# A change to a kernel

A Trainium2 kernel in Tile. Each change is traced through the code before it is run; then its result is given, and at the end why.

## The inputs

From the reference program:

~~~python
D_MODEL = 1024
BATCH = 1
SEQ = 2048
DEPTH = 1
HEAD_DIM = D_MODEL // 16
ATTN_HEADS = 6
ATTN_WIDTH = ATTN_HEADS * HEAD_DIM
ATTN_PATTERNS = ((128, 1), (512, 4), (2048, 16))
HEADS_PER_PATTERN = ATTN_HEADS // len(ATTN_PATTERNS)
CONV_GROUPS = 4
CONV_WIDTH = CONV_GROUPS * HEAD_DIM
CONV_TAPS = 31
LRU_HEADS = 6
LRU_WIDTH = LRU_HEADS * HEAD_DIM
LRU_CONV_TAPS = 4
LRU_C = 8.0
MIX_WIDTH = ATTN_WIDTH + CONV_WIDTH + LRU_WIDTH
D_FF = 4 * D_MODEL
RMS_EPS = 1e-6
LN_EPS = 1e-5
Q0 = 0
K0 = Q0 + ATTN_WIDTH
V0 = K0 + ATTN_WIDTH
CA0 = V0 + ATTN_WIDTH
CG0 = CA0 + CONV_WIDTH
LG0 = CG0 + CONV_WIDTH
LX0 = LG0 + LRU_WIDTH
IN_COLS = LX0 + LRU_WIDTH
kernel_name = "hymba_style_conv_dilattn_rglru_block"
_drawn_inputs = setup_inputs
def setup_inputs(seed: int = 0) -> dict:
    key = jax.random.key(seed)
    ks = jax.random.split(key, 20)
    n = jax.random.normal
    f32 = jnp.float32
    x = n(ks[0], (BATCH, SEQ, D_MODEL), f32)
    norm1_g = 1.0 + 0.02 * n(ks[1], (DEPTH, D_MODEL), f32)
    w_in = n(ks[2], (DEPTH, D_MODEL, IN_COLS), f32) * D_MODEL ** -0.5
    conv_dw_w = n(ks[3], (DEPTH, CONV_TAPS, CONV_WIDTH), f32) * CONV_TAPS ** -0.5
    conv_dw_b = 0.02 * n(ks[4], (DEPTH, CONV_WIDTH), f32)
    conv_ln_g = 1.0 + 0.02 * n(ks[5], (DEPTH, CONV_WIDTH), f32)
    conv_ln_b = 0.02 * n(ks[6], (DEPTH, CONV_WIDTH), f32)
    lru_conv_w = n(ks[7], (DEPTH, LRU_CONV_TAPS, LRU_WIDTH), f32) * LRU_CONV_TAPS ** -0.5
    lru_conv_b = 0.02 * n(ks[8], (DEPTH, LRU_WIDTH), f32)
    blk = LRU_WIDTH // LRU_HEADS
    lru_wa = n(ks[9], (DEPTH, LRU_HEADS, blk, blk), f32) * blk ** -0.5
    lru_ba = 0.02 * n(ks[10], (DEPTH, LRU_WIDTH), f32)
    lru_wx = n(ks[11], (DEPTH, LRU_HEADS, blk, blk), f32) * blk ** -0.5
    lru_bx = 0.02 * n(ks[12], (DEPTH, LRU_WIDTH), f32)
    a_c = jax.random.uniform(ks[13], (DEPTH, LRU_WIDTH), f32, 0.9, 0.999)
    a0 = a_c ** (1.0 / LRU_C)
    lru_lambda = jnp.log(a0) - jnp.log1p(-a0)
    w_out = n(ks[14], (DEPTH, MIX_WIDTH, D_MODEL), f32) * MIX_WIDTH ** -0.5
    norm2_g = 1.0 + 0.02 * n(ks[15], (DEPTH, D_MODEL), f32)
    w_up = n(ks[16], (DEPTH, D_MODEL, D_FF), f32) * D_MODEL ** -0.5
    w_down = n(ks[17], (DEPTH, D_FF, D_MODEL), f32) * D_FF ** -0.5
    final_g = 1.0 + 0.02 * n(ks[18], (D_MODEL,), f32)
    return {"x": x, "norm1_g": norm1_g, "w_in": w_in, "conv_dw_w": conv_dw_w, "conv_dw_b": conv_dw_b,
            "conv_ln_g": conv_ln_g, "conv_ln_b": conv_ln_b, "lru_conv_w": lru_conv_w, "lru_conv_b": lru_conv_b,
            "lru_wa": lru_wa, "lru_ba": lru_ba, "lru_wx": lru_wx, "lru_bx": lru_bx, "lru_lambda": lru_lambda,
            "w_out": w_out, "norm2_g": norm2_g, "w_up": w_up, "w_down": w_down, "final_g": final_g}
def setup_inputs(seed=0):
    import zlib
    import numpy as np
    out = dict(_drawn_inputs(seed))
    spreads = {}
    factors = {'norm1_g': 5.126,
     'conv_dw_b': 31.836,
     'conv_ln_g': 59.464,
     'conv_ln_b': 64.0,
     'lru_ba': 21.866,
     'lru_bx': 43.41,
     'norm2_g': 10.456,
     'final_g': 25.334,
     'lru_conv_b': 5.156}
    for name, (base, spread) in spreads.items():
        noise = np.random.default_rng([zlib.crc32(name.encode()), seed]).standard_normal(out[name].shape)
        drawn = base * np.exp(spread * noise) if base else spread * noise
        out[name] = __import__('jax').numpy.asarray(drawn.astype(out[name].dtype))
    for name, factor in factors.items():
        out[name] = (out[name] * factor).astype(out[name].dtype)
    return out
~~~

## The kernel

This version passes the check below.

~~~python
import numpy as np
import concourse.bass as bass
import concourse.tile as tile
from concourse import mybir
F32 = mybir.dt.float32
F32R = mybir.dt.float32r
AF = mybir.ActivationFunctionType
OP = mybir.AluOpType
PSUM = bass.MemoryType.PSUM
P = 128
D = 1024
S = 2048
HS = 1024
NB = 512
KT = D // P
F = 4096
HD = 64
CH = 4
TCKW = {"schedule_with_timeline_sim": False}
NCHUNK = F // P // CH
RMS_EPS = 1e-6
LN_EPS = 1e-5
TAPS = 31
LTAPS = 4
PATTERNS = ((128, 1), (512, 4), (2048, 16))
MASK = -1.0e30
LOW = -10_000_000
Q_T, K_T, V_T, CA_T, CG_T, LG_T, LX_T = 0, 3, 6, 9, 11, 13, 16
MIX_ORDER = [3, 4, 5, 6, 7, 0, 1, 2]
COLUMN_ORDER = [11, 9, 12, 10, 0, 3, 6, 1, 4, 7, 2, 5, 8, 16, 13, 17, 14, 18, 15]
VEC = {}
_n = 0
for _name, _w in (("norm1_g", KT), ("norm2_g", KT), ("final_g", KT), ("conv_dw_w", 2 * TAPS), ("conv_dw_b", 2),
                  ("conv_ln_g", 2), ("conv_ln_b", 2), ("lru_conv_w", 3 * LTAPS), ("lru_conv_b", 3),
                  ("lru_ba", 3), ("lru_bx", 3), ("lru_lambda", 3)):
    VEC[_name] = (_n, _w)
    _n += _w
VEC_N = _n
CONST_N = 6 * 256 + P
def shape_constants():
    c = np.zeros((P, CONST_N), np.float32)
    slopes = (2.0 ** (-8.0 * np.arange(1, 7) / 6)).astype(np.float32)
    i = np.arange(P)[:, None]
    j = np.arange(P)[None, :]
    for g, (window, dil) in enumerate(PATTERNS):
        if g < 2:
            prev, prev_ok = i + P - j, (i + P - j) <= window // dil
            own, own_ok = i - j, (i - j) >= 0
        else:
            same = (i // 64) == (j // 64)
            prev, prev_ok = 64 + (i % 64) - (j % 64), same
            own, own_ok = (i % 64) - (j % 64), same & ((i % 64) >= (j % 64))
        for h in range(2):
            s = slopes[2 * g + h]
            for n, (dist, ok) in enumerate(((prev, prev_ok), (own, own_ok))):
                bias = -s * (dil * dist).astype(np.float32)
                at = (2 * g + h) * 256 + n * P
                c[:, at:at + P] = np.where(ok, bias, np.float32(MASK))
    c[:, 6 * 256:] = np.eye(P, dtype=np.float32)
    return c
def body(tc, xt, w_in, w_out, w_up, w_down, vecs, lru_wa, lru_wx, consts, out):
    nc = tc.nc
    pools = []
    def pool(name, bufs, space=None):
        kw = {} if space is None else {"space": space}
        cm = tc.tile_pool(name=name, bufs=bufs, **kw)
        p = cm.__enter__()
        pools.append(cm)
        return p
    cst = pool("cst", 1)
    sp_ = pool("slots", 24)
    rp = pool("raw", 5)
    wp = pool("wsplit", 4)
    tp = pool("tmp", 3)
    rrp = pool("rows", 2)
    mp = pool("mix", 11)
    pm = pool("pmain", 4, PSUM)
    px = pool("pattn", 3, PSUM)
    pc = pool("pconv", 1, PSUM)
    head = pool("head", 1)
    def slot():
        return sp_.tile([P, HS], F32R, name="slot", tag="S")
    def acc_tile():
        return accp.tile([P, HS], F32, name="acc", tag="ACC")
    def z_tile():
        return head.tile([P, HS], F32, name="z", tag="Z", bufs=3)
    def wide_tile():
        return head.tile([P, HS + 32], F32, name="wide", tag="W", bufs=5)
    def work(h):
        return wide_tile() if h == 0 else mtile()
    def raw_tile():
        return rp.tile([P, NB], F32, name="raw", tag="RAW")
    def tmp_tile():
        return tp.tile([P, NB], F32, name="tmp", tag="T")
    def row_tile():
        return rrp.tile([P, HS], F32, name="row", tag="RR")
    def mtile():
        return mp.tile([P, 544], F32, name="m", tag="M")
    def main_bank():
        return pm.tile([P, NB], F32, name="mm", tag="mm")
    def mix_bank():
        return px.tile([P, NB], F32, name="mb", tag="mb")
    def conv_bank():
        return pc.tile([P, NB], F32, name="cb", tag="cb")
    def low():
        return tc.high_priority(offset=LOW)
    def first():
        return tc.high_priority()
    zscr = tc.dram_tile([9, P, S], F32, name="zscr")
    uscr = tc.dram_tile([2, P, S + 32], F32, name="uscr")
    lscr = tc.dram_tile([3, P, S + 32], F32, name="lscr")
    gscr = tc.dram_tile([3, P, S], F32, name="gscr")
    oscr = tc.dram_tile([3, P, S], F32, name="oscr")
    mscr = tc.dram_tile([8, P, S], F32, name="mscr")
    vec = cst.tile([P, VEC_N], F32, name="vec")
    nc.sync.dma_start(vec, vecs)
    con = cst.tile([P, CONST_N], F32, name="con")
    ident = con[:, 6 * 256:]
    ones_d = cst.tile([P, P], F32, name="ones_d")
    nc.gpsimd.memset(ones_d, 1.0 / D)
    ones_c = cst.tile([P, P], F32, name="ones_c")
    nc.gpsimd.memset(ones_c, 1.0 / 256)
    eps_r = cst.tile([P, 1], F32, name="eps_r")
    nc.gpsimd.memset(eps_r, RMS_EPS)
    eps_l = cst.tile([P, 1], F32, name="eps_l")
    nc.gpsimd.memset(eps_l, LN_EPS)
    wab = cst.tile([P, 6 * P], F32, name="wab")
    splus = cst.tile([P, 16], F32, name="splus")
    mcol = [cst.tile([P, 48], F32, name=f"mcol{h}") for h in range(2)]
    ncol = [cst.tile([P, 48], F32, name=f"ncol{h}") for h in range(2)]
    lcol = [cst.tile([P, 48], F32, name=f"lcol{h}") for h in range(2)]
    def v(name, i=0, n=1):
        at = VEC[name][0] + i
        return vec[:, at:at + n]
    def setup():
        nc.sync.dma_start(con, consts)
        nc.gpsimd.memset(wab, 0.0)
        for m, w in enumerate((lru_wa, lru_wx)):
            for t in range(3):
                for j in range(2):
                    at = (m * 3 + t) * P + j * HD
                    nc.sync.dma_start(wab[j * HD:(j + 1) * HD, at:at + HD], w[2 * t + j])
        zero = cst.tile([P, 32], F32, name="zero")
        nc.gpsimd.memset(zero, 0.0)
        for t in range(2):
            nc.sync.dma_start(uscr[t][:, 0:32], zero)
        for t in range(3):
            nc.sync.dma_start(lscr[t][:, 0:32], zero)
        lam = v("lru_lambda", 0, 3)
        w = [splus[:, 3 * i:3 * i + 3] for i in range(5)]
        nc.scalar.activation(w[0], lam, AF.Abs)
        nc.scalar.activation(w[0], w[0], AF.Exp, scale=-1.0)
        nc.vector.tensor_scalar(w[1], w[0], 2.0, None, op0=OP.add)
        nc.vector.reciprocal(w[1], w[1])
        nc.vector.tensor_tensor(w[0], w[0], w[1], OP.mult)
        nc.vector.tensor_tensor(w[1], w[0], w[0], OP.mult)
        nc.vector.memset(w[2], 1.0 / 19)
        for n in range(17, 0, -2):
            nc.vector.tensor_tensor(w[2], w[2], w[1], OP.mult)
            nc.vector.tensor_scalar(w[2], w[2], 1.0 / n, None, op0=OP.add)
        nc.vector.scalar_tensor_tensor(w[2], w[2], 2.0, w[0], op0=OP.mult, op1=OP.mult)
        nc.vector.tensor_scalar(w[3], lam, -1.0, 0.0, op0=OP.mult, op1=OP.max)
        nc.vector.tensor_add(w[2], w[2], w[3])
        nc.vector.tensor_scalar(w[3], w[2], 8.0, None, op0=OP.mult)
        nc.vector.tensor_scalar(w[4], w[2], -8.0, None, op0=OP.mult)
    def split(raw, h, l, scale=None):
        if scale is None:
            nc.scalar.copy(h, raw)
            nc.vector.tensor_sub(l, raw, h.bitcast(F32))
        else:
            nc.scalar.activation(h, raw, AF.Copy, scale=scale)
            nc.vector.scalar_tensor_tensor(l, raw, scale, h.bitcast(F32), op0=OP.mult, op1=OP.subtract)
    def load_w(src):
        raw = raw_tile()
        nc.sync.dma_start(raw, src)
        h = wp.tile([P, NB], F32R, name="wh", tag="WH")
        l = wp.tile([P, NB], F32R, name="wl", tag="WL")
        split(raw, h, l)
        return h, l
    def products(banks, w, n, a, first_, last_):
        wh, wl = w
        ah, al = a
        sl = slice(n * P, (n + 1) * P)
        for b, bank in enumerate(banks):
            cols = slice(b * NB, (b + 1) * NB)
            nc.tensor.matmul(bank, wh[:, sl], ah[:, cols], start=first_, stop=False)
        for b, bank in enumerate(banks):
            cols = slice(b * NB, (b + 1) * NB)
            nc.tensor.matmul(bank, wh[:, sl], al[:, cols], start=False, stop=False)
        for b, bank in enumerate(banks):
            cols = slice(b * NB, (b + 1) * NB)
            nc.tensor.matmul(bank, wl[:, sl], ah[:, cols], start=False, stop=last_)
    def sum_squares(sq, k, blk, src):
        cols = slice(blk * NB, (blk + 1) * NB)
        if k == 0:
            nc.scalar.activation(sq[:, cols], src, AF.Square)
        else:
            t = tmp_tile()
            nc.scalar.activation(t, src, AF.Square)
            nc.vector.tensor_add(sq[:, cols], sq[:, cols], t)
    def mean_bank(sq, blk):
        bank = main_bank()
        with first():
            nc.tensor.matmul(bank, ones_d, sq[:, blk * NB:(blk + 1) * NB], start=True, stop=True)
        return bank
    def groups(tiles, first_pair, last_pair):
        out_, i = [], 0
        n = len(tiles)
        if first_pair:
            out_.append(tiles[:2])
            i = 2
        stop = n - 2 if last_pair else n
        while i < stop:
            out_.append(tiles[i:i + 1])
            i += 1
        if last_pair:
            out_.append(tiles[stop:])
        return out_
    def project(src, group, acts, nk, evac):
        banks = [[main_bank() for _ in range(2)] for _ in group]
        w = {}
        for k in range(nk):
            for i, t in enumerate(group):
                if k % 4 == 0:
                    w[i] = load_w(src(t, k // 4))
                products(banks[i], w[i], k % 4, acts[k], k == 0, k == nk - 1)
        for i, t in enumerate(group):
            evac(t, banks[i])
    def inproj(h):
        acts = []
        sq = row_tile()
        for k in range(KT):
            hh, ll = slot(), slot()
            for blk in range(2):
                cols = slice(blk * NB, (blk + 1) * NB)
                raw = raw_tile()
                nc.sync.dma_start(raw, xt[k][:, h * HS + blk * NB:h * HS + (blk + 1) * NB])
                split(raw, hh[:, cols], ll[:, cols], v("norm1_g", k))
                sum_squares(sq, k, blk, raw)
            acts.append((hh, ll))
        r1 = row_tile()
        for blk in range(2):
            cols = slice(blk * NB, (blk + 1) * NB)
            bank = mean_bank(sq, blk)
            nc.scalar.activation(r1[:, cols], bank, AF.Sqrt, bias=eps_r)
            nc.vector.reciprocal(r1[:, cols], r1[:, cols])
        gates = {}
        tok = slice(h * HS, (h + 1) * HS)
        ptok = slice(32 + h * HS, 32 + (h + 1) * HS)
        def evac(t, banks):
            z = z_tile()
            for b, bank in enumerate(banks):
                cols = slice(b * NB, (b + 1) * NB)
                r = r1[:, cols]
                zc = z[:, cols]
                if t < CA_T:
                    g = t % 3
                    src = bank
                    if g == 1:
                        zc = zc.rearrange("p (r s) -> p s r", r=4)
                        src = bank.rearrange("p (s r) -> p s r", r=4)
                        r = r.rearrange("p (s r) -> p s r", r=4)
                    elif g == 2:
                        zc = z.rearrange("p (r s) -> p s r", r=16)[:, b * 32:(b + 1) * 32, :]
                        src = bank.rearrange("p (s r) -> p s r", r=16)
                        r = r.rearrange("p (s r) -> p s r", r=16)
                    if t < K_T:
                        nc.vector.scalar_tensor_tensor(zc, src, HD ** -0.5, r, op0=OP.mult, op1=OP.mult)
                    else:
                        nc.vector.tensor_mul(zc, src, r)
                else:
                    nc.vector.tensor_mul(zc, bank, r)
                    if CA_T <= t < CG_T:
                        nc.vector.tensor_mul(zc, zc, gates[t - CA_T][:, cols])
            if t < CA_T:
                nc.sync.dma_start(zscr[t][:, tok], z)
            elif t < CG_T:
                nc.sync.dma_start(uscr[t - CA_T][:, ptok], z)
            elif t < LG_T:
                nc.scalar.activation(z, z, AF.Sigmoid)
                gates[t - CG_T] = z
            elif t < LX_T:
                nc.scalar.activation(z, z, AF.Gelu_apprx_tanh)
                nc.sync.dma_start(gscr[t - LG_T][:, tok], z)
            else:
                nc.sync.dma_start(lscr[t - LX_T][:, ptok], z)
        for grp in groups(COLUMN_ORDER, h == 0, True):
            project(lambda t, q: w_in[t][:, q * NB:(q + 1) * NB], grp, acts, KT, evac)
    def conv_mixer(h):
        n = HS if h == 0 else NB
        for t0 in range(h * HS, (h + 1) * HS, n):
            ys = []
            for t in range(2):
                u = work(h)
                nc.sync.dma_start(u[:, :n + 30], uscr[t][:, t0 + 2:t0 + n + 32])
                a = work(h)[:, :n]
                nc.vector.tensor_scalar(a, u[:, 0:n], v("conv_dw_w", t * TAPS), v("conv_dw_b", t), op0=OP.mult, op1=OP.add)
                for k in range(1, TAPS):
                    nc.vector.scalar_tensor_tensor(a, u[:, k:k + n], v("conv_dw_w", t * TAPS + k), a, op0=OP.mult, op1=OP.add)
                ys.append(a)
            for c in range(0, n, NB):
                yc = [a[:, c:c + NB] for a in ys]
                s = mtile()[:, :NB]
                nc.vector.tensor_add(s, yc[0], yc[1])
                bank = conv_bank()
                with first():
                    nc.tensor.matmul(bank, ones_c, s, start=True, stop=True)
                for a in yc:
                    nc.vector.tensor_sub(a, a, bank)
                q0 = mtile()[:, :NB]
                nc.scalar.activation(s, yc[0], AF.Square)
                nc.scalar.activation(q0, yc[1], AF.Square)
                nc.vector.tensor_add(q0, q0, s)
                bank = conv_bank()
                with first():
                    nc.tensor.matmul(bank, ones_c, q0, start=True, stop=True)
                nc.scalar.activation(s, bank, AF.Sqrt, bias=eps_l)
                nc.vector.reciprocal(s, s)
                for t, a in enumerate(yc):
                    nc.vector.tensor_mul(a, a, s)
                    nc.scalar.activation(a, a, AF.Silu, scale=v("conv_ln_g", t), bias=v("conv_ln_b", t))
                    nc.sync.dma_start(mscr[3 + t][:, t0 + c:t0 + c + NB], a)
    state = cst.tile([P, 3], F32, name="state")
    def lru_mixer(h):
        n = HS if h == 0 else NB
        for t0 in range(h * HS, (h + 1) * HS, n):
            for t in range(3):
                x = work(h)
                nc.sync.dma_start(x[:, :n + 3], lscr[t][:, t0 + 29:t0 + n + 32])
                gg = work(h)[:, :n]
                nc.sync.dma_start(gg, gscr[t][:, t0:t0 + n])
                u = work(h)[:, :n]
                nc.vector.tensor_scalar(u, x[:, 0:n], v("lru_conv_w", t * LTAPS), v("lru_conv_b", t), op0=OP.mult, op1=OP.add)
                for k in range(1, LTAPS):
                    nc.vector.scalar_tensor_tensor(u, x[:, k:k + n], v("lru_conv_w", t * LTAPS + k), u, op0=OP.mult, op1=OP.add)
                r, i = work(h)[:, :n], work(h)[:, :n]
                for m, (dst, name) in enumerate(((r, "lru_ba"), (i, "lru_bx"))):
                    for c in range(0, n, NB):
                        bank = conv_bank()
                        with first():
                            nc.tensor.matmul(bank, wab[:, (m * 3 + t) * P:(m * 3 + t + 1) * P], u[:, c:c + NB], start=True, stop=True)
                        nc.scalar.activation(dst[:, c:c + NB], bank, AF.Sigmoid, bias=v(name, t))
                nc.vector.tensor_mul(u, u, i)
                a = work(h)[:, :n]
                nc.scalar.activation(a, r, AF.Exp, scale=splus[:, 12 + t:13 + t])
                nc.scalar.activation(r, r, AF.Tanh, scale=splus[:, 9 + t:10 + t])
                nc.scalar.activation(i, a, AF.Square)
                nc.vector.scalar_tensor_tensor(r, i, 1.0, r, op0=OP.add, op1=OP.mult)
                nc.scalar.activation(r, r, AF.Sqrt)
                nc.vector.tensor_mul(u, u, r)
                init = 0.0 if t0 == 0 else state[:, t:t + 1]
                nc.vector.tensor_tensor_scan(i, a, u, init, OP.mult, OP.add)
                if t0 + n < S:
                    nc.vector.tensor_copy(state[:, t:t + 1], i[:, n - 1:n])
                nc.vector.tensor_mul(gg, gg, i)
                nc.sync.dma_start(mscr[5 + t][:, t0:t0 + n], gg)
    def attn_batch(h, g, bt):
        c0 = h * HS + bt * NB
        q = mtile()[:, :NB]
        nc.sync.dma_start(q, zscr[Q_T + g][:, c0:c0 + NB])
        k = mtile()[:, :NB]
        nc.sync.dma_start(k, zscr[K_T + g][:, c0:c0 + NB])
        vv = mtile()[:, :NB]
        nc.sync.dma_start(vv, zscr[V_T + g][:, c0:c0 + NB])
        back = (P, NB, HS)[g]
        lead = 1 if g == 0 else 4
        has_prev = c0 - back >= 0
        kp = vp = None
        if has_prev:
            kp = mtile()[:, :lead * P]
            nc.sync.dma_start(kp, zscr[K_T + g][:, c0 - back:c0 - back + lead * P])
            vp = mtile()[:, :lead * P]
            nc.sync.dma_start(vp, zscr[V_T + g][:, c0 - back:c0 - back + lead * P])
        def to_tokens(src, n):
            bank = mix_bank()
            with first():
                for u in range(n):
                    nc.tensor.transpose(bank[:, u * P:(u + 1) * P], src[:, u * P:(u + 1) * P], ident)
            dst = mtile()[:, :n * P]
            nc.scalar.copy(dst, bank[:, :n * P])
            return dst
        vt = to_tokens(vv, 4)
        vpt = to_tokens(vp, lead) if has_prev else None
        ob = mix_bank()
        for u in range(4):
            sl = slice(u * P, (u + 1) * P)
            if g == 0:
                prev = (k, vt, slice((u - 1) * P, u * P)) if u else ((kp, vpt, slice(0, P)) if has_prev else None)
            else:
                prev = (kp, vpt, sl) if has_prev else None
            col = (g * 8 + bt * 4 + u) * 2
            s = mix_bank()
            sb = mtile()[:, :NB]
            for j in range(2):
                hp = slice(j * HD, (j + 1) * HD)
                lo = 0 if prev else P
                with first():
                    if prev:
                        nc.tensor.matmul(s[:, j * 256:j * 256 + P], q[hp, sl], prev[0][hp, prev[2]], start=True, stop=True)
                    nc.tensor.matmul(s[:, j * 256 + P:j * 256 + 256], q[hp, sl], k[hp, sl], start=True, stop=True)
                at = (2 * g + j) * 256
                nc.vector.tensor_tensor_reduce(
                    sb[:, j * 256 + lo:j * 256 + 256], s[:, j * 256 + lo:j * 256 + 256], con[:, at + lo:at + 256],
                    1.0, -3.0e38, OP.add, OP.max, mcol[h][:, col + j:col + j + 1])
            nc.vector.tensor_scalar(ncol[h][:, col:col + 2], mcol[h][:, col:col + 2], -1.0, None, op0=OP.mult)
            for j in range(2):
                lo = 0 if prev else P
                pj = sb[:, j * 256 + lo:j * 256 + 256]
                nc.scalar.activation(pj, pj, AF.Exp, bias=ncol[h][:, col + j:col + j + 1],
                                     accum_out=lcol[h][:, col + j:col + j + 1])
            pt = mix_bank()
            with first():
                for n in range(4):
                    if n % 2 or prev:
                        nc.tensor.transpose(pt[:, n * P:(n + 1) * P], sb[:, n * P:(n + 1) * P], ident)
            ps = mtile()[:, :NB]
            if prev:
                nc.scalar.copy(ps, pt)
            else:
                for j in range(2):
                    nc.scalar.copy(ps[:, j * 256 + P:j * 256 + 256], pt[:, j * 256 + P:j * 256 + 256])
            for j in range(2):
                hp = slice(j * HD, (j + 1) * HD)
                with first():
                    if prev:
                        pc = slice(prev[2].start + j * HD, prev[2].start + (j + 1) * HD)
                        nc.tensor.matmul(ob[hp, sl], prev[1][:, pc], ps[:, j * 256:j * 256 + P], start=True, stop=False)
                    oc = slice(u * P + j * HD, u * P + (j + 1) * HD)
                    nc.tensor.matmul(ob[hp, sl], vt[:, oc], ps[:, j * 256 + P:j * 256 + 256], start=not prev, stop=True)
        return ob
    def attn_pattern(h, g):
        t0 = h * HS
        if g < 2:
            for bt in range(2):
                ob = attn_batch(h, g, bt)
                o = mtile()[:, :NB]
                if g == 0:
                    nc.scalar.copy(o, ob)
                else:
                    nc.scalar.copy(o.rearrange("p (s r) -> p r s", r=4), ob.rearrange("p (r s) -> p r s", r=4))
                nc.sync.dma_start(oscr[g][:, t0 + bt * NB:t0 + (bt + 1) * NB], o)
        else:
            o = [mtile()[:, :NB] for _ in range(2)]
            for bt in range(2):
                ob = attn_batch(h, g, bt).rearrange("p (r s) -> p r s", r=8)
                for b in range(2):
                    dst = o[b].rearrange("p (s r) -> p r s", r=16)[:, bt * 8:(bt + 1) * 8, :]
                    nc.scalar.copy(dst, ob[:, :, b * 32:(b + 1) * 32])
            for b in range(2):
                nc.sync.dma_start(oscr[g][:, t0 + b * NB:t0 + (b + 1) * NB], o[b])
    def rows_bank(cols, g, bt):
        bank = mix_bank()
        c = (g * 8 + bt * 4) * 2
        wide = mtile()[:, :NB]
        nc.scalar.copy(wide.rearrange("p (c w) -> p c w", w=HD), cols[:, c:c + 8].unsqueeze(2).to_broadcast([P, 8, HD]))
        with first():
            for u in range(4):
                nc.tensor.transpose(bank[:, u * P:(u + 1) * P], wide[:, u * P:(u + 1) * P], ident)
        return bank
    def natural(tiles, g, bt):
        if g == 0:
            return [(tiles[bt], slice(0, NB), None)]
        if g == 1:
            return [(tiles[bt].rearrange("p (s r) -> p r s", r=4), None, None)]
        return [(tiles[b].rearrange("p (s r) -> p r s", r=16)[:, bt * 8:(bt + 1) * 8, :], None, b) for b in range(2)]
    def unit_view(bank, g, b):
        if g == 0:
            return bank
        if g == 1:
            return bank.rearrange("p (r s) -> p r s", r=4)
        return bank.rearrange("p (r s) -> p r s", r=8)[:, :, b * 32:(b + 1) * 32]
    def combine(h):
        ms = []
        for g in range(3):
            tiles = [mtile()[:, :NB] for _ in range(2)]
            for bt in range(2):
                bank = rows_bank(mcol[h], g, bt)
                for dst, _, b in natural(tiles, g, bt):
                    nc.scalar.copy(dst, unit_view(bank, g, b))
            ms.append(tiles)
        top = [mtile()[:, :NB] for _ in range(2)]
        for b in range(2):
            nc.vector.tensor_max(top[b], ms[0][b], ms[1][b])
            nc.vector.tensor_max(top[b], top[b], ms[2][b])
            for g in range(3):
                nc.vector.tensor_sub(ms[g][b], ms[g][b], top[b])
                nc.scalar.activation(ms[g][b], ms[g][b], AF.Exp)
        for g in range(3):
            part = [mtile()[:, :NB] for _ in range(2)] if g == 2 else None
            for bt in range(2):
                bank = rows_bank(lcol[h], g, bt)
                if g == 1:
                    part = {bt: mtile()[:, :NB]}
                dsts = natural(top if g == 0 else part, g, bt)
                for (dst, _, b), (e, _, _) in zip(dsts, natural(ms[g], g, bt)):
                    nc.vector.tensor_mul(dst, unit_view(bank, g, b), e)
                if g == 1:
                    nc.vector.tensor_add(top[bt], top[bt], part[bt])
            if g == 2:
                for b in range(2):
                    nc.vector.tensor_add(top[b], top[b], part[b])
        for b in range(2):
            nc.vector.reciprocal(top[b], top[b])
            t0 = h * HS + b * NB
            for g in range(3):
                o = mtile()[:, :NB]
                nc.sync.dma_start(o, oscr[g][:, t0:t0 + NB])
                nc.vector.tensor_mul(ms[g][b], ms[g][b], top[b])
                nc.vector.tensor_mul(o, o, ms[g][b])
                nc.sync.dma_start(mscr[g][:, t0:t0 + NB], o)
    def mixers(h):
        with low():
            conv_mixer(h)
            for g in range(3):
                attn_pattern(h, g)
            lru_mixer(h)
            combine(h)
    def outproj(h):
        acts = []
        for k in MIX_ORDER:
            hh, ll = slot(), slot()
            for blk in range(2):
                cols = slice(blk * NB, (blk + 1) * NB)
                raw = raw_tile()
                nc.sync.dma_start(raw, mscr[k][:, h * HS + blk * NB:h * HS + (blk + 1) * NB])
                split(raw, hh[:, cols], ll[:, cols])
            acts.append((hh, ll))
        sq = row_tile()
        x1 = [None] * KT
        order = []
        def evac(d, banks):
            x1[d] = acc_tile()
            for b, bank in enumerate(banks):
                cols = slice(b * NB, (b + 1) * NB)
                raw = raw_tile()
                nc.sync.dma_start(raw, xt[d][:, h * HS + b * NB:h * HS + (b + 1) * NB])
                nc.vector.tensor_add(x1[d][:, cols], bank, raw)
                sum_squares(sq, len(order), b, x1[d][:, cols])
            order.append(d)
        xs = [None] * KT
        def split_x1(d):
            hh, ll = slot(), slot()
            for b in range(2):
                cols = slice(b * NB, (b + 1) * NB)
                split(x1[d][:, cols], hh[:, cols], ll[:, cols], v("norm2_g", d))
            xs[d] = (hh, ll)
        for grp in groups(list(range(KT)), False, True):
            project(lambda t, q: w_out[t][:, q * NB:(q + 1) * NB], grp, acts, KT, evac)
            if grp[-1] < 4:
                split_x1(grp[-1])
        for d in range(4, KT):
            split_x1(d)
        ms = row_tile()
        for b in range(2):
            cols = slice(b * NB, (b + 1) * NB)
            bank = mean_bank(sq, b)
            nc.scalar.activation(ms[:, cols], bank, AF.Identity, bias=eps_r)
        for d in range(KT):
            for b in range(2):
                cols = slice(b * NB, (b + 1) * NB)
                nc.vector.tensor_mul(x1[d][:, cols], x1[d][:, cols], ms[:, cols])
        return x1, xs, ms
    def mlp(h, x1, xs, ms):
        for c in range(NCHUNK):
            ffs = []
            def evac_up(t, banks):
                hh, ll = slot(), slot()
                for b, bank in enumerate(banks):
                    cols = slice(b * NB, (b + 1) * NB)
                    r = tmp_tile()
                    nc.scalar.activation(r, bank, AF.Relu)
                    nc.vector.tensor_mul(r, r, r)
                    split(r, hh[:, cols], ll[:, cols])
                ffs.append((hh, ll))
            for i in range(CH):
                project(lambda t, q: w_up[t][:, q * NB:(q + 1) * NB], [c * CH + i], xs, KT, evac_up)
            def evac_down(d, banks):
                for b, bank in enumerate(banks):
                    cols = slice(b * NB, (b + 1) * NB)
                    nc.vector.tensor_add(x1[d][:, cols], x1[d][:, cols], bank)
            for d in range(KT):
                project(lambda t, q: w_down[c][t], [d], ffs, CH, evac_down)
        for b in range(2):
            nc.vector.reciprocal(ms[:, b * NB:(b + 1) * NB], ms[:, b * NB:(b + 1) * NB])
        sq = row_tile()
        for b in range(2):
            cols = slice(b * NB, (b + 1) * NB)
            for d in range(KT):
                nc.vector.tensor_mul(x1[d][:, cols], x1[d][:, cols], ms[:, cols])
                sum_squares(sq, d, b, x1[d][:, cols])
            bank = mean_bank(sq, b)
            nc.scalar.activation(sq[:, cols], bank, AF.Sqrt, bias=eps_r)
            nc.vector.reciprocal(sq[:, cols], sq[:, cols])
            for d in range(KT):
                nc.vector.scalar_tensor_tensor(x1[d][:, cols], x1[d][:, cols], v("final_g", d), sq[:, cols], op0=OP.mult, op1=OP.mult)
                nc.sync.dma_start(out[d][:, h * HS + b * NB:h * HS + (b + 1) * NB], x1[d][:, cols])
    inproj(0)
    setup()
    mixers(0)
    inproj(1)
    pools.pop().__exit__(None, None, None)
    accp = pool("acc", 8)
    mixers(1)
    for h in range(2):
        mlp(h, *outproj(h))
    for cm in reversed(pools):
        cm.__exit__(None, None, None)
_LAUNCH = (("xt", (KT, P, S)), ("w_in", (19, P, KT * P)), ("w_out", (KT, P, KT * P)), ("w_up", (F // P, P, KT * P)),
           ("w_down", (NCHUNK, KT, P, CH * P)), ("vecs", (P, VEC_N)), ("lru_wa", (6, HD, HD)), ("lru_wx", (6, HD, HD)),
           ("consts", (P, CONST_N)))
def kernel(**inputs):
    import concourse.bacc as bacc
    from concourse.bass_utils import run_bass_kernel_spmd
    a = {k: np.asarray(x) for k, x in inputs.items()}
    def lhs(w, m):
        return w.reshape(KT, P, m, P).transpose(2, 1, 0, 3).reshape(m, P, KT * P)
    def chan(x):
        return x.reshape(-1, x.shape[-1] // P, P).transpose(2, 1, 0).reshape(P, -1)
    arrays = {
        "xt": a["x"][0].T.reshape(KT, P, S),
        "w_in": lhs(a["w_in"][0], 19),
        "w_out": lhs(a["w_out"][0].reshape(KT, P, D)[MIX_ORDER].reshape(D, D), KT),
        "w_up": lhs(a["w_up"][0], F // P),
        "w_down": a["w_down"][0].reshape(NCHUNK, CH, P, KT, P).transpose(0, 3, 2, 1, 4).reshape(NCHUNK, KT, P, CH * P),
        "vecs": np.concatenate([chan(a[n] if n == "final_g" else a[n][0]) for n in VEC], axis=1),
        "lru_wa": a["lru_wa"][0],
        "lru_wx": a["lru_wx"][0],
        "consts": shape_constants(),
    }
    arrays = {f"in_{k}": np.ascontiguousarray(x) for k, x in arrays.items()}
    nc = bacc.Bacc("TRN2", target_bir_lowering=False, num_devices=1)
    args = [nc.dram_tensor(f"in_{n}", shape, F32, kind="ExternalInput").ap() for n, shape in _LAUNCH]
    out = nc.dram_tensor("out", (KT, P, S), F32, kind="ExternalOutput").ap()
    with tile.TileContext(nc, **TCKW) as tc:
        body(tc, *args, out)
    r = run_bass_kernel_spmd(nc, [arrays], core_ids=[0])
    got = r.results[0]["out"]
    return np.ascontiguousarray(got.reshape(D, S).T).reshape(1, S, D)
~~~

## The check

Each version is built for the chip and then run in the instruction-level simulator with its race detector on. The run must end, and the outputs must be finite and agree with the reference within bounds. A version can fail by a data race, a semaphore race, a deadlock, NaN or inf, wrong values, a read of memory that it has not written, or a refusal by the build. The simulator fills memory that was never written with NaN and refuses most reads of bytes that still belong to an earlier tile. Tile gives a tile its slot at its first write; tiles of one tag take their slots in the order in which the code first writes them, while other ready work may be reordered; a deadlock over slots is found when the kernel is built. The race detector takes semaphore waits and drains, with what follows from them, as order. Queue order serves between TensorE's matmuls and transposes, except in the row-tile case below; on another engine it does not order a compute instruction's write after an earlier compute instruction's read, whatever the distance. It also counts as data races, when nothing orders them, two engines on one PSUM bank and 32-partition quadrant, reads included; two matmuls from different row tiles of one tiling mode into one bank and quadrant; and two Pool instructions in which different Q7 cores both read or both write the same 16 partitions, the cores being counted from each operand's start partition. A wait on an engine's compute instruction covers its earlier compute instructions. Most reads of SBUF or PSUM bytes last written under another tensor's name are refused, padding included.

## Change 1, to the kernel above

~~~diff
--- before.py
+++ after.py
@@ -111,6 +111,8 @@
     lscr = tc.dram_tile([3, P, S + 32], F32, name="lscr")
     gscr = tc.dram_tile([3, P, S], F32, name="gscr")
     oscr = tc.dram_tile([3, P, S], F32, name="oscr")
+    rscr = tc.dram_tile([3, 4, S], F32, name="rscr")
+    wscr = tc.dram_tile([3, 2, S], F32, name="wscr")
     mscr = tc.dram_tile([8, P, S], F32, name="mscr")
     vec = cst.tile([P, VEC_N], F32, name="vec")
     nc.sync.dma_start(vec, vecs)
@@ -126,9 +128,8 @@
     nc.gpsimd.memset(eps_l, LN_EPS)
     wab = cst.tile([P, 6 * P], F32, name="wab")
     splus = cst.tile([P, 16], F32, name="splus")
-    mcol = [cst.tile([P, 48], F32, name=f"mcol{h}") for h in range(2)]
+    stat = [cst.tile([P, 96], F32, name=f"stat{h}") for h in range(2)]
     ncol = [cst.tile([P, 48], F32, name=f"ncol{h}") for h in range(2)]
-    lcol = [cst.tile([P, 48], F32, name=f"lcol{h}") for h in range(2)]
     def v(name, i=0, n=1):
         at = VEC[name][0] + i
         return vec[:, at:at + n]
@@ -198,8 +199,8 @@
             t = tmp_tile()
             nc.scalar.activation(t, src, AF.Square)
             nc.vector.tensor_add(sq[:, cols], sq[:, cols], t)
-    def mean_bank(sq, blk):
-        bank = main_bank()
+    def mean_bank(sq, blk, bank=None):
+        bank = main_bank() if bank is None else bank
         with first():
             nc.tensor.matmul(bank, ones_d, sq[:, blk * NB:(blk + 1) * NB], start=True, stop=True)
         return bank
@@ -220,6 +221,8 @@
         banks = [[main_bank() for _ in range(2)] for _ in group]
         w = {}
         for k in range(nk):
+            if k == len(acts):
+                acts.more()
             for i, t in enumerate(group):
                 if k % 4 == 0:
                     w[i] = load_w(src(t, k // 4))
@@ -227,24 +230,34 @@
         for i, t in enumerate(group):
             evac(t, banks[i])
     def inproj(h):
-        acts = []
         sq = row_tile()
-        for k in range(KT):
-            hh, ll = slot(), slot()
+        class Acts(list):
+            def more(self):
+                k = len(self)
+                hh, ll = slot(), slot()
+                for blk in range(2):
+                    cols = slice(blk * NB, (blk + 1) * NB)
+                    raw = raw_tile()
+                    nc.sync.dma_start(raw, xt[k][:, h * HS + blk * NB:h * HS + (blk + 1) * NB])
+                    split(raw, hh[:, cols], ll[:, cols], v("norm1_g", k))
+                    sum_squares(sq, k, blk, raw)
+                self.append((hh, ll))
+        acts = Acts()
+        if h:
+            while len(acts) < KT:
+                acts.more()
+        cols_ = groups(COLUMN_ORDER, h == 0, True)
+        r1 = row_tile()
+        def norm():
             for blk in range(2):
                 cols = slice(blk * NB, (blk + 1) * NB)
-                raw = raw_tile()
-                nc.sync.dma_start(raw, xt[k][:, h * HS + blk * NB:h * HS + (blk + 1) * NB])
-                split(raw, hh[:, cols], ll[:, cols], v("norm1_g", k))
-                sum_squares(sq, k, blk, raw)
-            acts.append((hh, ll))
-        r1 = row_tile()
-        for blk in range(2):
-            cols = slice(blk * NB, (blk + 1) * NB)
-            bank = mean_bank(sq, blk)
-            nc.scalar.activation(r1[:, cols], bank, AF.Sqrt, bias=eps_r)
-            nc.vector.reciprocal(r1[:, cols], r1[:, cols])
+                bank = mean_bank(sq, blk, None if h else mix_bank())
+                nc.scalar.activation(r1[:, cols], bank, AF.Sqrt, bias=eps_r)
+                nc.vector.reciprocal(r1[:, cols], r1[:, cols])
+        if h:
+            norm()
         gates = {}
+        held = []
         tok = slice(h * HS, (h + 1) * HS)
         ptok = slice(32 + h * HS, 32 + (h + 1) * HS)
         def evac(t, banks):
@@ -284,8 +297,13 @@
                 nc.sync.dma_start(gscr[t - LG_T][:, tok], z)
             else:
                 nc.sync.dma_start(lscr[t - LX_T][:, ptok], z)
-        for grp in groups(COLUMN_ORDER, h == 0, True):
-            project(lambda t, q: w_in[t][:, q * NB:(q + 1) * NB], grp, acts, KT, evac)
+        for grp in cols_:
+            ready = len(acts) == KT
+            project(lambda t, q: w_in[t][:, q * NB:(q + 1) * NB], grp, acts, KT, evac if ready else lambda t, b_: held.append((t, b_)))
+            if not ready:
+                norm()
+                for t, b_ in held:
+                    evac(t, b_)
     def conv_mixer(h):
         n = HS if h == 0 else NB
         for t0 in range(h * HS, (h + 1) * HS, n):
@@ -388,7 +406,10 @@
                 prev = (k, vt, slice((u - 1) * P, u * P)) if u else ((kp, vpt, slice(0, P)) if has_prev else None)
             else:
                 prev = (kp, vpt, sl) if has_prev else None
-            col = (g * 8 + bt * 4 + u) * 2
+            unit = g * 8 + bt * 4 + u
+            top = stat[h][:, 4 * unit:4 * unit + 2]
+            tot = stat[h][:, 4 * unit + 2:4 * unit + 4]
+            neg = ncol[h][:, 2 * unit:2 * unit + 2]
             s = mix_bank()
             sb = mtile()[:, :NB]
             for j in range(2):
@@ -401,13 +422,12 @@
                 at = (2 * g + j) * 256
                 nc.vector.tensor_tensor_reduce(
                     sb[:, j * 256 + lo:j * 256 + 256], s[:, j * 256 + lo:j * 256 + 256], con[:, at + lo:at + 256],
-                    1.0, -3.0e38, OP.add, OP.max, mcol[h][:, col + j:col + j + 1])
-            nc.vector.tensor_scalar(ncol[h][:, col:col + 2], mcol[h][:, col:col + 2], -1.0, None, op0=OP.mult)
+                    1.0, -3.0e38, OP.add, OP.max, top[:, j:j + 1])
+            nc.vector.tensor_scalar(neg, top, -1.0, None, op0=OP.mult)
             for j in range(2):
                 lo = 0 if prev else P
                 pj = sb[:, j * 256 + lo:j * 256 + 256]
-                nc.scalar.activation(pj, pj, AF.Exp, bias=ncol[h][:, col + j:col + j + 1],
-                                     accum_out=lcol[h][:, col + j:col + j + 1])
+                nc.scalar.activation(pj, pj, AF.Exp, bias=neg[:, j:j + 1], accum_out=tot[:, j:j + 1])
             pt = mix_bank()
             with first():
                 for n in range(4):
@@ -448,66 +468,61 @@
                     nc.scalar.copy(dst, ob[:, :, b * 32:(b + 1) * 32])
             for b in range(2):
                 nc.sync.dma_start(oscr[g][:, t0 + b * NB:t0 + (b + 1) * NB], o[b])
-    def rows_bank(cols, g, bt):
+    def stat_rows(h, g, b):
         bank = mix_bank()
-        c = (g * 8 + bt * 4) * 2
-        wide = mtile()[:, :NB]
-        nc.scalar.copy(wide.rearrange("p (c w) -> p c w", w=HD), cols[:, c:c + 8].unsqueeze(2).to_broadcast([P, 8, HD]))
         with first():
-            for u in range(4):
-                nc.tensor.transpose(bank[:, u * P:(u + 1) * P], wide[:, u * P:(u + 1) * P], ident)
-        return bank
-    def natural(tiles, g, bt):
-        if g == 0:
-            return [(tiles[bt], slice(0, NB), None)]
-        if g == 1:
-            return [(tiles[bt].rearrange("p (s r) -> p r s", r=4), None, None)]
-        return [(tiles[b].rearrange("p (s r) -> p r s", r=16)[:, bt * 8:(bt + 1) * 8, :], None, b) for b in range(2)]
-    def unit_view(bank, g, b):
-        if g == 0:
-            return bank
-        if g == 1:
-            return bank.rearrange("p (r s) -> p r s", r=4)
-        return bank.rearrange("p (r s) -> p r s", r=8)[:, :, b * 32:(b + 1) * 32]
+            if g < 2:
+                for u in range(4):
+                    unit = g * 8 + b * 4 + u
+                    dst = bank[0:4, u * P:(u + 1) * P] if g == 0 else bank[0:4, u:NB:4]
+                    nc.tensor.transpose(dst, stat[h][:, 4 * unit:4 * unit + 4], ident)
+            else:
+                eye = ident.rearrange("p (j s) -> p j s", j=2)[:, :, b * 32:(b + 1) * 32]
+                rows = bank[0:4, :].rearrange("p (s r) -> p r s", r=16)
+                for u in range(8):
+                    unit = 16 + u
+                    nc.tensor.matmul(rows[:, 2 * u:2 * u + 2, :], stat[h][:, 4 * unit:4 * unit + 4], eye, start=True, stop=True)
+        row = mtile()
+        nc.scalar.copy(row[0:4, :NB], bank[0:4, :])
+        nc.sync.dma_start(rscr[g][:, h * HS + b * NB:h * HS + (b + 1) * NB], row[0:4, :NB])
     def combine(h):
-        ms = []
+        t0 = h * HS
         for g in range(3):
-            tiles = [mtile()[:, :NB] for _ in range(2)]
-            for bt in range(2):
-                bank = rows_bank(mcol[h], g, bt)
-                for dst, _, b in natural(tiles, g, bt):
-                    nc.scalar.copy(dst, unit_view(bank, g, b))
-            ms.append(tiles)
-        top = [mtile()[:, :NB] for _ in range(2)]
+            for b in range(2):
+                stat_rows(h, g, b)
+        ml = mtile()
+        m = ml[:, 0:48].rearrange("p (g w) -> p g w", g=3)
+        l = ml[:, 48:96].rearrange("p (g w) -> p g w", g=3)
+        top, tot = ml[:, 96:112], ml[:, 112:128]
+        for g in range(3):
+            for dst, k in ((m, 0), (l, 2)):
+                for j in range(2):
+                    nc.sync.dma_start(dst[j * HD:(j + 1) * HD, g, :],
+                                      rscr[g][k + j, t0:t0 + HS].rearrange("(c w) -> c w", w=16))
+        def wide(a):
+            return a.unsqueeze(1).to_broadcast([P, 3, 16])
+        nc.vector.tensor_max(top, m[:, 0, :], m[:, 1, :])
+        nc.vector.tensor_max(top, top, m[:, 2, :])
+        nc.vector.tensor_tensor(m, m, wide(top), OP.subtract)
+        nc.scalar.activation(m, m, AF.Exp)
+        nc.vector.tensor_tensor(l, l, m, OP.mult)
+        nc.vector.tensor_add(tot, l[:, 0, :], l[:, 1, :])
+        nc.vector.tensor_add(tot, tot, l[:, 2, :])
+        nc.vector.reciprocal(tot, tot)
+        nc.vector.tensor_tensor(m, m, wide(tot), OP.mult)
+        for g in range(3):
+            for j in range(2):
+                nc.sync.dma_start(wscr[g][j, t0:t0 + HS].rearrange("(c w) -> c w", w=16), m[j * HD:(j + 1) * HD, g, :])
         for b in range(2):
-            nc.vector.tensor_max(top[b], ms[0][b], ms[1][b])
-            nc.vector.tensor_max(top[b], top[b], ms[2][b])
+            c = slice(t0 + b * NB, t0 + (b + 1) * NB)
             for g in range(3):
-                nc.vector.tensor_sub(ms[g][b], ms[g][b], top[b])
-                nc.scalar.activation(ms[g][b], ms[g][b], AF.Exp)
-        for g in range(3):
-            part = [mtile()[:, :NB] for _ in range(2)] if g == 2 else None
-            for bt in range(2):
-                bank = rows_bank(lcol[h], g, bt)
-                if g == 1:
-                    part = {bt: mtile()[:, :NB]}
-                dsts = natural(top if g == 0 else part, g, bt)
-                for (dst, _, b), (e, _, _) in zip(dsts, natural(ms[g], g, bt)):
-                    nc.vector.tensor_mul(dst, unit_view(bank, g, b), e)
-                if g == 1:
-                    nc.vector.tensor_add(top[bt], top[bt], part[bt])
-            if g == 2:
-                for b in range(2):
-                    nc.vector.tensor_add(top[b], top[b], part[b])
-        for b in range(2):
-            nc.vector.reciprocal(top[b], top[b])
-            t0 = h * HS + b * NB
-            for g in range(3):
+                w = mtile()[:, :NB]
+                for j in range(2):
+                    nc.sync.dma_start(w[j * HD:(j + 1) * HD, :], wscr[g][j:j + 1, c].to_broadcast([HD, NB]))
                 o = mtile()[:, :NB]
-                nc.sync.dma_start(o, oscr[g][:, t0:t0 + NB])
-                nc.vector.tensor_mul(ms[g][b], ms[g][b], top[b])
-                nc.vector.tensor_mul(o, o, ms[g][b])
-                nc.sync.dma_start(mscr[g][:, t0:t0 + NB], o)
+                nc.sync.dma_start(o, oscr[g][:, c])
+                nc.vector.tensor_mul(o, o, w)
+                nc.sync.dma_start(mscr[g][:, c], o)
     def mixers(h):
         with low():
             conv_mixer(h)
~~~

### Trace

1. The hunks in order.
 - DRAM tiles `rscr` [3,4,S] and `wscr` [3,2,S] are added.
 - `mcol`/`lcol` merge into `stat[h]` [P,96]; `ncol` stays.
 - `mean_bank` takes an optional bank.
 - `project` calls `acts.more()` when `k == len(acts)`.
 - `inproj` builds activations lazily for h=0, with `norm()`, `held`, and mean banks from tag `mb`.
 - `attn_batch` writes statistics to `top`, `tot`, `neg`.
 - `rows_bank`, `natural` and `unit_view` go; `stat_rows` and a new `combine` (tags `M`, `mb`) come in.

2. `project`, first trips, h=0. `groups(COLUMN_ORDER, True, True)` gives the first group [11, 9]. At k=0 `len(acts)` is 0, so `more()` makes slots 1-2, writes `sq` with Square for both blocks and appends; `acts[0]` exists. At k=4 the length is 4, so `more()` runs and the second weight quarter loads. At k=7 the length goes to 8. Later groups have k<8, so the call never fires. Could a plain list reach `.more()`? In `outproj` `acts` has 8 entries with nk=8, `xs` has 8, and `ffs` has 4 with nk=CH=4. It is never reached.

3. Banks in that first group. Two tiles take 2×2 = 4 `mm` slots, which is all of `pm`. The evacuation needs `r1`, and `r1` needs a mean matmul. Would that matmul ask for a fifth `mm` slot? `mean_bank(sq, blk, None if h else mix_bank())` takes `mb`, which has 3 slots and no user yet. Both means fit. After them `for t, b_ in held: evac(t, b_)` empties the four banks, and the second group's `mm` slots follow. No cycle forms. For h=1 `norm()` runs before any group, takes `mm` slots and releases them after the Sqrt.

4. Held order: 11 first, then 9. Tile 11 lies between CG_T=11 and LG_T=13, so it sets `gates[0]`; tile 9 reads `gates[9-9]`. The gate exists. `ready` is False for the first group only, so `norm()` runs once. In the last group (14, 18 and so on by the pairing) `ready` is True and `evac` is used directly.

5. Rotating tags. In `RR` (2 slots), `sq` is first written at `more(0)` and `r1` in `norm()`; code order is sq0, r1_0, sq1, r1_1, and each successor waits only on readers of an earlier tile, none of which needs it. In `RAW` (5), the order is now two x blocks, two weight pieces, two x blocks; every raw tile is consumed by a split and a Square that need only slots, `WH`/`WL` (4 each), tmp and, at k=0, the `RR` slot of `sq`. Slots: 16 of 24 for h=0; the h=1 set takes 8 free ones and then waits for h=0 matmuls, which do not depend on it. The suspicion of a deadlock closes.

6. `stat` indices. unit = g*8+bt*4+u runs 0..23. Unit 0 has `top` 0:2 and `tot` 2:4; unit 13 has 52:54 and 54:56; unit 23 has 92:94 and 94:96, inside 96. Every `top` column comes from `tensor_tensor_reduce`, every `tot` column from `accum_out`, both for j=0,1. So all 96 columns are written before `stat_rows` reads them. `neg` reaches 2*23+2 = 48. The SBUF bytes are equal: two tiles of 384 B replace four of 192 B per partition.

7. `stat_rows`, g=0: transpose of [128,4] against the [128,128] identity gives [4,128] at columns u*128, so four cover 512. For g=1, `inproj` places token s*4+r at column r*128+s within its 512 block, and unit u is residue r=u. `bank[0:4, u:NB:4]` is columns u, u+4, ..., 128 of them, and thus natural order; u=3 ends at 511. The Trainium skill's warning on stepped transpose outputs concerns 1- and 2-byte elements; these are fp32.

8. `stat_rows`, g=2: token s*16+r sits at r*64+s across the 1024 half. Unit 16+u holds r=2u on partitions 0-63 and 2u+1 on 64-127. For b=1 `eye` picks identity columns 32..63 and 96..127 as [P,2,32]. The product is [4,2,32] = stat[jr*64+32+s', c]. `rows[:, 2u:2u+2, :]` addresses columns s'*16+2u+jr, the natural token in block 1. Over u=0..7 all 512 columns are written. Each value is one times the statistic plus zeros of finite statistics: every query row has its own diagonal key, so no maximum stays at MASK.

9. Do eight `start=True` matmuls in one bank harm each other? The Trainium skill's PSUM page says `first_mm` clears bits, not data, over the bank and written quadrants; the groups use disjoint columns and none accumulates later. All are K=128 from partition 0, one row tile, in queue order. ScalarE reads `bank[0:4, :]` after them through a tracked dependency, and the bank is released after that copy.

10. `rscr` traffic. `row[0:4, :NB]` is written whole, then stored as [4,512] at h*1024+b*512. Six stores cover three patterns of 1024 tokens. The reads `rscr[g][k+j, t0:t0+HS]` as [64,16] use rows 0,1 for m and 2,3 for l. These match the order top0, top1, tot0, tot1. The same DRAM tile names carry the store-to-load dependency, as tracked accesses of `rscr`.

11. `ml` columns: m 0:48, l 48:96, top 96:112, tot 112:128, inside 544. Twelve DMAs fill all 128 partitions of 0:96; partition j*64+c column w is token 16c+w of head j. The vector operands are all SBUF and start at partition 0; `wide(top)` repeats [P,16] to [P,3,16] with a zero step as an input. No PSUM pair and no quadrant mismatch arise.

12. Arithmetic: m becomes exp(m_g-top), l becomes l_g times it, `tot` sums three, and m times the reciprocal gives the weight. The removed code computed the same ratio. The largest term has exp(0)=1 and a sum of at least 1, so the reciprocal is finite.

13. `wscr` stores are m[j*64:(j+1)*64, g, :] to row j; the read `wscr[g][j:j+1, c]` spreads a row over 64 partitions. Head j's outputs lie at partitions j*64 in `ob`, so `w` matches `o`. Both halves of `w` are loaded before the multiply. A DMA source may repeat, by the Trainium skill's DMA page. Is the `M` tag enough? At the peak `ml` plus pairs of w and o, or rows, fit in 11, fewer than before.

14. The riskiest new access is the g=2 matmul with a 3-D moving view and a strided PSUM output; its dims 2×32 agree, and step 8's coverage closes it. Nothing met in steps 2-13 stays open, apart from builder support for these views, which the printed lines do not contradict. A pass is forecast.

Verdict before the run: it passes the check (chance of passing: 83 in 100).

### Result

The version passed the check.

## Why change 1 passed

A near version deadlocked:

~~~text
DeadlockException: Deadlock detected!
Tile mm_366 (needed by I-367, InstMatmult from kernel.py::205) is waiting for a slot of tag 'mm' (without tag= or offset=, a tile's tag is its name) of pool 'pmain' (bufs=4); all of that tag's slots are held by mm_118, mm_119, mm_120, mm_121.
Tile wh_522 (needed by I-524, InstTensorCopy from kernel.py::169) is waiting for a slot of tag 'WH' of pool 'wsplit' (bufs=4); all of that tag's slots are held by wh_388, wh_418, wh_454, wh_484.
Tile raw_682 (needed by I-683, InstDMACopy from kernel.py::176) is waiting for a slot of tag 'RAW' of pool 'raw' (bufs=5); all of that tag's slots are held by raw_520, raw_550, raw_586, raw_616, raw_652.
[cut]
~~~

From that version to this one:

~~~diff
--- before.py
+++ after.py
@@ -200,6 +200,6 @@
             nc.scalar.activation(t, src, AF.Square)
             nc.vector.tensor_add(sq[:, cols], sq[:, cols], t)
-    def mean_bank(sq, blk):
-        bank = main_bank()
+    def mean_bank(sq, blk, bank=None):
+        bank = main_bank() if bank is None else bank
         with first():
             nc.tensor.matmul(bank, ones_d, sq[:, blk * NB:(blk + 1) * NB], start=True, stop=True)
@@ -252,5 +252,5 @@
             for blk in range(2):
                 cols = slice(blk * NB, (blk + 1) * NB)
-                bank = mean_bank(sq, blk)
+                bank = mean_bank(sq, blk, None if h else mix_bank())
                 nc.scalar.activation(r1[:, cols], bank, AF.Sqrt, bias=eps_r)
                 nc.vector.reciprocal(r1[:, cols], r1[:, cols])
~~~

The easiest place to break is the first group of `inproj(0)`. `groups(COLUMN_ORDER, h == 0, True)` starts with [11, 9], so `project` takes 2×2 = 4 `mm` tiles, all of `pm = pool("pmain", 4, PSUM)`. Their evacuation reads `r1`, which `norm()` makes only after the group from a mean over `sq`. The change defers it through `held.append((t, b_))`, so the four banks stay taken while the mean needs a bank.

The line that keeps this right is `bank = mean_bank(sq, blk, None if h else mix_bank())`. It draws on tag `mb` of `pattn`, with 3 slots and no earlier user.

The near version called `mean_bank(sq, blk)`, which took `main_bank()`. Its message shows that cycle: mm_366, needed by I-367 at the matmul of `mean_bank` (counting from the hunk header gives that line), waits on mm_118 to mm_121. These are the four held banks, and their readers wait for `r1`. The WH and RAW waits are likely later groups stalled behind it.

The deciding rule, from the code and the message, is that a slot is freed only after its tile's last access, for these banks the evacuation's read. For h=1 `norm()` runs before any group, so `mm` is safe there.

On a chip. No chip run of this version is shown, and a pass in the simulator leaves that open.

The trace in hindsight. The forecast was right. Step 3 decided it: it counted 4 `mm` slots, asked whether the mean needs a fifth, and closed on `mix_bank()`, the line whose absence deadlocked the near version.

Step 4 is false in "the last group (14, 18 and so on by the pairing)": `COLUMN_ORDER` ends 17, 14, 18, 15, so the last pair is [18, 15] and 14 stands alone. Step 5 is false in "every raw tile is consumed by a split and a Square": weight tiles from `load_w` are only split. Step 2 is false in "the second weight quarter": a `w_in` tile row has `KT * P` = 1024 columns and `load_w` takes `NB` = 512 of them, so k=4 loads the second half. None of these alters the finding.

Step 14 ranked the g=2 matmul view as riskiest, though the bank cycle was the nearer danger. The result settles its doubt about builder support for the views.

To carry over. When evacuation of held PSUM banks is deferred until a later matmul's result, count the tag's slots while they are held, and check that this matmul's bank comes from a tag with a free slot.
